# A change to a kernel

A Trainium2 kernel in Tile. Each change is traced through the code before it is run; then its result is given, and at the end why.

## The inputs

From the reference program:

~~~python
D_MODEL = 1024
BATCH = 1
SEQ = 256
DEPTH = 2
HEAD_DIM = 64
N_HEADS_A = 8
N_HEADS_B = 8
N_HEADS_C = 8
N_HEADS_D = 8
MOBA_BLOCK = 256
MOBA_TOPK = 3
MOBA_Q_CHUNK = 32
DILATED_BRANCHES = ((128, 1), (512, 4), (2048, 16))
Q_BLOCK = 128
MLA_Q_RANK = 256
MLA_KV_RANK = 256
MLA_NOPE_DIM = 64
MLA_ROPE_DIM = 32
MLA_V_DIM = 64
ROPE_THETA = 10000.0
REL_BUCKETS = 32
REL_MAX_DIST = 2048
D_FF = 2816
CONV_WIDTH = 3
NORM_EPS = 1e-6
N_EVEN = (DEPTH + 1) // 2
N_ODD = DEPTH // 2
AB_IN = 3 * HEAD_DIM * (N_HEADS_A + N_HEADS_B)
AB_OUT = HEAD_DIM * (N_HEADS_A + N_HEADS_B)
CD_IN = MLA_Q_RANK + MLA_KV_RANK + MLA_ROPE_DIM + 3 * HEAD_DIM * N_HEADS_D
CD_OUT = MLA_V_DIM * N_HEADS_C + HEAD_DIM * N_HEADS_D
N_META = 16
EPS = 1e-6
A_HEADS = 4
A_HEAD_DIM = 64
A_WIDTH = A_HEADS * A_HEAD_DIM
A_DECAY_RANK = 64
A_ICLR_RANK = 64
A_GATE_RANK = 128
A_GN_EPS = 64e-5
A_DECAY_SCALE = 0.6065306597126334
A_TOTAL = 3 * A_WIDTH + 2 * A_DECAY_RANK + 2 * A_ICLR_RANK + A_GATE_RANK
def setup_inputs(seed=0):
    out = dict(first_inputs(seed))
    for name, value in second_inputs(seed + 1).items():
        if name != "x":
            out[name + "_2"] = value
    return out
def setup_inputs(seed=0):
    import zlib
    import numpy as np
    out = dict(_drawn_inputs(seed))
    spreads = {}
    factors = {'mla_q_norm_g': 8.0,
     'ffn_conv_b': 2.738,
     'rw_gn_g_2': 5.429,
     'rw_gn_b_2': 5.88,
     'gl_norm_g_2': 5.336,
     'norm2_g_2': 3.317,
     'final_g_2': 2.76}
    for name, (base, spread) in spreads.items():
        noise = np.random.default_rng([zlib.crc32(name.encode()), seed]).standard_normal(out[name].shape)
        drawn = base * np.exp(spread * noise) if base else spread * noise
        out[name] = jnp.asarray(drawn.astype(out[name].dtype))
    for name, factor in factors.items():
        out[name] = (out[name] * factor).astype(out[name].dtype)
    return out
~~~

## The kernel

This version passes the check below. Parts that the changes do not touch are left out, as marked.

~~~python
import numpy as np
L, S, D, KD = 272, 256, 1024, 8
FF, FFE, NE, CAP = 2816, 1408, 16, 34
def _c(a):
    return np.ascontiguousarray(a)
def _cols(v):
    return np.asarray(v).reshape(-1, 128).T
def _slab(w):
    k, n = w.shape
    return w.reshape(k // 128, 128, n).transpose(1, 0, 2)
def _chunks(w, groups):
    return np.concatenate([_slab(w[:, g]).reshape(128, -1) for g in groups], axis=1)
# ... lines 13 to 38 left out
    return _c(np.concatenate(arrs, axis=1))
def constants():
# ... lines 41 to 64 left out
    oh = np.zeros((32, 384), f32)
    ok = (d >= 0) & (d < S)
    oh[_t5_bucket(np.maximum(d, 0)), np.arange(384)] = ok
    base_a = np.where(ok, 0.0, -1e30)
    mult = (d <= 128).astype(int) + ((d % 4 == 0) & (d <= 512)) + ((d % 16 == 0) & (d <= 2048))
# ... lines 70 to 89 left out
    for dd in range(2):
        f = (lambda a, b: a < b) if dd == 0 else (lambda a, b: a > b)
        g = (lambda a, b: a <= b) if dd == 0 else (lambda a, b: a >= b)
        parts = [g(pq, q64), f(pq, q64)]
# ... lines 94 to 103 left out
    for n in range(5):
        items.append((f"lv{n}", np.where(rev, lv[n, 1], lv[n, 0])))
    items.append(("id32", r32 == q[None]))
    t = np.arange(320)
    items.append(("gs", np.tile(np.concatenate([t % 64 != 0, t % 64 != 63]), (128, 1))))
    out["cst_2"] = _pack(C2, items)
    return out
# ... lines 111 to 117 stand in the diff
    A["xT"] = _c(_slab(_c(x.T)).reshape(128, -1))
    A["metaT"] = _c(_slab(_c(I["meta_2"].T)).reshape(128, -1))
    A["cT"] = _c(_cols(I["c"][0]))
    A["relT"] = _c(I["rel_bias"].T)
    v = []
    for l in range(2):
        v += [_cols(I["ada_b"][l]), _cols(I["mix_pre_g"][l]), _cols(I["mix_post_g"][l]), _cols(I["ffn_pre_g"][l]),
              _cols(I["ffn_post_g"][l])]
        v += [_cols(I["ffn_conv_w"][l][j]) for j in range(3)] + [_cols(I["ffn_conv_b"][l])]
    v += [_cols(I["mla_q_norm_g"][0]), _cols(I["mla_kv_norm_g"][0])]
    A["vec1"] = _c(np.concatenate(v, 1))
    v = []
    for l in range(2):
        g64 = np.asarray(I["gl_norm_g_2"][l])
        v += [_cols(I["norm1_g_2"][l]), _cols(I["rw_shift_2"][l][0]), _cols(I["rw_shift_2"][l][1])]
        v += [_cols(I["rw_w0_2"][l][d]) for d in range(2)] + [_cols(I["rw_a0_2"][l][d]) for d in range(2)]
        v += [_cols(I[n][l]) for n in ("rw_k_k_2", "rw_k_a_2", "rw_r_k_2", "rw_gn_g_2", "rw_gn_b_2", "df_subln_g_2")]
        v += [_cols(I["gl_gate_b_2"][l][d]) for d in range(2)] + [np.concatenate([g64, g64])[:, None]]
        v += [_cols(I["norm2_g_2"][l])]
    v += [_cols(I["final_g_2"])]
    A["vec2"] = _c(np.concatenate(v, 1))
    A["dlam"] = _c(np.broadcast_to(np.asarray(I["df_lam_2"]).reshape(1, 512), (128, 512)))
    sw = []
    for l in range(2):
        gate = np.zeros((128, 256), np.float32)
        for d in range(2):
# ... lines 144 to 150 stand in the diff
    w = lambda n: np.asarray(I[n])[0]
    A["ab_in"] = _c(w("ab_w_in").reshape(8, 128, 6, 512).transpose(2, 1, 0, 3).reshape(6, 128, 4096))
    A["ab_out"] = _c(w("ab_w_out").reshape(8, 128, 2, 512).transpose(2, 1, 0, 3).reshape(2, 128, 4096))
    A["cd_out"] = _c(w("cd_w_out").reshape(8, 128, 2, 512).transpose(2, 1, 0, 3).reshape(2, 128, 4096))
    ci = w("cd_w_in")
    main = np.concatenate([ci[:, :512], ci[:, 544:]], 1)
    A["cd_in"] = _c(main.reshape(8, 128, 4, 512).transpose(2, 1, 0, 3).reshape(4, 128, 4096))
    A["cd_kr"] = _c(_slab(np.concatenate([ci[:, 512:544], ci[:, 528:544], ci[:, 512:528]], 1)).reshape(128, 512))
    uq = w("mla_w_uq").reshape(256, 8, 96)
    uq = np.concatenate([uq, uq[:, :, 80:96], uq[:, :, 64:80]], 2).reshape(256, 1024)
    A["uqkv"] = _c(np.concatenate([_slab(uq).reshape(128, -1), _slab(w("mla_w_ukv")).reshape(128, -1)], 1))
    up = np.asarray(I["ffn_w_up"])
# ... lines 163 to 170 left out
    A["w_in2"] = _c(np.stack([_chunks(np.asarray(I["w_in_2"][l]), W2_GROUPS) for l in range(2)]))
    A["w_out2"] = _c(np.asarray(I["w_out_2"]).reshape(2, 8, 128, 2, 512)[:, MIX_ORDER].transpose(0, 3, 2, 1, 4)
                     .reshape(2, 2, 128, 4096))
    eg = [_r(0, 512), _r(512, 1024), _r(1024, 1408)]
    for n in ("1", "3"):
        e = np.asarray(I[f"e_w{n}_2"]).reshape(2, NE, 8, 128, FFE).transpose(0, 1, 3, 2, 4)
        o = np.empty((2, NE, 128, 8 * FFE), np.float32)
        off = 0
        for g in eg:
            m = 8 * len(g)
            o[..., off:off + m] = e[..., g].reshape(2, NE, 128, m)
            off += m
# ... lines 183 to 188 stand in the diff
WA = 3.0
WB = 2.0
TURNS = 1
DW = 1
SQ = 4
LAG = 4
LT = 1
# ... lines 196 to 219 left out
OP = mybir.AluOpType
AX = mybir.AxisListType
EPS = 1e-6
# ... lines 223 to 246 left out
        for _ in range(TURNS * len(self.q)):
# ... lines 248 to 259 left out
        if gen is not None and gen in self.q:
            self.q.remove(gen)
            self.q.appendleft(gen)
        while self.q and (gen is None or gen in self.q):
# ... lines 264 to 267 left out
class Kit:
    def __init__(self, ctx, tc, A, O):
        self.tc, self.nc, self.A, self.O, self.ctx = tc, tc.nc, A, O, ctx
# ... lines 271 to 274 left out
        self.ps = ctx.enter_context(tc.tile_pool(name="ps", bufs=8, space=bass.MemoryType.PSUM))
# ... lines 276 to 280 left out
        self.ident = self.cst("ident")
        self.ones = self.cst("ones")
# ... lines 283 to 287 left out
    def cst(self, name):
        o, n = CA[name]
        return self.ca[:, o:o + n]
    def bank(self, name="bank"):
        return self.ps.tile([128, 512], F32, name=name, tag="bank")
    def load(self, src, n=4096):
# ... lines 294 to 297 left out
        self.last = self.nc.sync.dma_start(out=t[:, :n], in_=src)
        return t
    def mm(self, out, lhsT, rhs, start=True, stop=True):
        self.nc.tensor.matmul(out, lhsT, rhs, start=start, stop=stop, skip_group_check=True)
    def mm3(self, out, a, b, start=True, stop=True):
        self.mm(out, a[0], b[0], start, False)
        self.mm(out, a[0], b[1], False, False)
        self.mm(out, a[1], b[0], False, stop)
# ... lines 306 to 313 left out
    def units(self, thunks, ahead=1):
        todo, ready = deque(thunks), deque()
        while todo or ready:
            while todo and len(ready) <= ahead:
                src = todo.popleft()()
                ready.append(self.split(src, src.shape[1]))
            yield ready.popleft()
    def cols(self, src, ms, nk=KD, width=512):
# ... lines 322 to 327 left out
    def rows(self, src):
        box = []
        def one(i):
            if not box:
                box.append(self.load(src))
            return box[0].rearrange("p (k n) -> p k n", k=KD)[:, 2 * i:2 * i + 2]
        return [lambda i=i: one(i) for i in range(4)]
    def tr(self, out, in_, n=None):
        k = in_.shape[0]
        self.nc.tensor.transpose(out, in_, self.ident[:k, :k] if n is None else n)
    def tr_mm(self, out, in_, n):
        self.mm(out, in_, n)
    def rstd(self, ps_cols, n, scale, eps=EPS):
        nc = self.nc
        v = self.tiny.tile([128, 24], F32, name="rv")
        nc.vector.tensor_scalar(v[:, :n], ps_cols, scale, eps, op0=OP.mult, op1=OP.add)
# ... lines 344 to 349 stand in the diff
    T0 = 16
    two = lambda t: (t[0], t[1])
    with ExitStack() as cx:
        K.hl = cx.enter_context(tc.tile_pool(name="hl1", bufs=HL1))
# ... lines 354 to 356 left out
        v1 = P1.tile([128, A["vec1"].shape[1]], F32, name="v1")
# ... lines 358 to 360 left out
        work = cx.enter_context(tc.tile_pool(name="wk1", bufs=1))
# ... lines 362 to 389 left out
        def need(l, third):
            g = ADA.get((l, third))
            if g is not None and (l, third) not in MOD:
                if g in fill.q:
                    fill.finish(g)
                else:
                    for _ in g:
                        pass
# ... lines 398 to 402 left out
            return t
        def gate_gain(l, g, s, name):
# ... lines 405 to 430 stand in the diff
                nc.vector.scalar_tensor_tensor(t, x[:, k, T0:], gs[:, k:k + 1], bc, op0=OP.mult, op1=OP.mult)
                nc.scalar.activation(hT[0][:, k], t, AF.Identity, bias=sh[:, k:k + 1])
# ... lines 433 to 440 left out
        def post_norm(st, z, last=False):
            fill(100.0)
            with tc.high_priority(offset=HP1):
                bc = scale_of(st)
                st = K.bank()
                for p in range(4):
                    zs = z[:, 2 * p:2 * p + 2]
                    nc.vector.tensor_tensor(zs, zs, bc[:, None, :].to_broadcast([128, 2, S]), op=OP.mult)
# ... lines 449 to 456 stand in the diff
        def fm(us, hT, emit, n=4, nk=KD):
            for i in range(0, n, 2):
                ps = K.bank()
                if i == 0:
                    w = [next(us), next(us)]
                    for k in range(nk):
                        for a in range(2):
                            K.mm3(ps[:, a * S:a * S + S], (w[a][0][:, k], w[a][1][:, k]), (hT[0][:, k], hT[1][:, k]),
                                  k == 0 and a == 0, k == nk - 1)
                    yield 0.654 * nk
# ... lines 467 to 519 left out
        def pv_heads(h, pr, v, heads, hh, o_ps):
            nk = h + 1
# ... lines 522 to 567 left out
        def even_mixer(hT, oT, cy, bias):
            P = cy.enter_context(tc.tile_pool(name="even", bufs=1))
# ... lines 570 to 601 left out
        def odd_mixer(hT, oT, cy, c1v):
            P = cy.enter_context(tc.tile_pool(name="odd", bufs=1))
# ... lines 604 to 626 left out
            def stick_b(h, G, zs, az):
                m, nk = G * 128, h + 1
# ... lines 629 to 637 left out
            def stick_c(h, js, hh, at, o_ps):
                nk, G = h + 1, len(js)
# ... lines 640 to 651 left out
            def mla_projs():
# ... lines 653 to 655 left out
                def wu(f):
                    if not wbox:
                        wbox.append(K.load(A["uqkv"]))
# ... lines 659 to 663 left out
                                      [:, :, 512 * g:512 * g + 512]) for g in range(2)]
                us = K.units(th)
# ... lines 666 to 675 stand in the diff
                        nc.vector.tensor_scalar(cr[:, c], pv[:, m], v1[:, og + c:og + c + 1], None, op0=OP.mult)
                yield from fm(us, hT, emit)
                w = next(us)
# ... lines 679 to 690 stand in the diff
                nc.vector.tensor_tensor(kf[64:96], t1[:, 0:1].to_broadcast([32, 8, S]),
                                        t1[:, 1:2].to_broadcast([32, 8, S]), op=OP.add)
                yield None
                bc = K.bank()
# ... lines 695 to 701 stand in the diff
                    nc.scalar.activation(cn[0][:, c], cr[:, c], AF.Copy)
                    nc.vector.tensor_tensor(cn[1][:, c], cr[:, c], cn[0][:, c].bitcast(F32), op=OP.subtract)
                yield None
                cq = [t[:, 0:2] for t in cn]
                for g in range(2):
                    w = next(us)
                    for i in range(2):
                        ps = K.bank()
                        for m in range(2):
                            c0 = 256 * i + 128 * m
                            for k in range(2):
                                K.mm3(ps[:, m * S:m * S + S], (w[0][:, k, c0:c0 + 128], w[1][:, k, c0:c0 + 128]),
                                      (cq[0][:, k], cq[1][:, k]), k == 0, k == 1)
                        pv = ps.rearrange("p (m t) -> p m t", m=2)
                        gs = slice(4 * g + 2 * i, 4 * g + 2 * i + 2)
# ... lines 717 to 725 left out
                for c0 in (0, 64):
                    src = ukv(wbox[0])[:, :, :, c0:c0 + 64]
# ... lines 728 to 759 left out
            def z_of(i):
                h, js = STEPS[i]
                G = len(js)
# ... lines 763 to 802 left out
        def conv_ffn(l, hT, gp, cy):
            P = cy.enter_context(tc.tile_pool(name="ffn", bufs=1))
# ... lines 805 to 807 left out
            NC_ = 22
# ... lines 809 to 838 left out
            gs = {}
# ... lines 840 to 883 left out
            last = [(next(us), gs.pop(c)) for c in range(NC_ - LT, NC_)]
# ... lines 885 to 891 left out
        def bias_table(BP, BG, BD):
# ... lines 893 to 900 left out
            gs = BG.tile([16, 384], F32, name="gs")
# ... lines 902 to 907 left out
            src = bass.AP(tensor=ap.tensor, offset=ap.offset, ap=[[1, 128], [384, 16], [1, 256]])
            return hk, src
        for l in range(2):
            with ExitStack() as cm:
# ... lines 912 to 914 left out
                with ExitStack() as cy:
                    MIXW[0] = cy.enter_context(tc.tile_pool(name="mixw", bufs=4))
                    K.widen(cy, f"wm{l}", (EXM0, 0)[l])
                    if l == 0:
                        BP = cy.enter_context(tc.tile_pool(name="bpre", bufs=1))
                        BD = cy.enter_context(tc.tile_pool(name="bdr", bufs=1, space=bass.MemoryType.DRAM))
                        with tc.tile_pool(name="bg", bufs=1) as BG:
# ... lines 922 to 924 left out
                    if l == 0:
                        nst = K.bank()
# ... lines 927 to 929 left out
                    with tc.high_priority(offset=HP1):
                        bc = scale_of(nst)
# ... lines 932 to 949 left out
                src = A["ab_out" if l == 0 else "cd_out"]
                us = K.units(K.cols(src[0], range(4)) + K.cols(src[1], range(4)))
                fill.add(ADA[l, 2])
                nst = out_proj(us, oT, gp, cm.enter_context(tc.tile_pool(name="zp", bufs=1)))
            tap(f"xm{l}", x)
            with ExitStack() as cy:
# ... lines 956 to 959 left out
                with tc.high_priority(offset=HP1):
                    bc = scale_of(nst)
# ... lines 962 to 964 left out
                pre_norm(hT, bc, gs_f, MOD[l, 1][:, 8:16])
                nst = conv_ffn(l, hT, gp_f, cy)
                if l == 0:
                    fill.add(ADA[1, 1])
            tap(f"xf{l}", x)
# ... lines 970 to 980 stand in the diff
    DEC = 0.6065306597126334
    with ExitStack() as c2x:
        P2 = c2x.enter_context(tc.tile_pool(name="p2", bufs=1))
        v2 = P2.tile([128, A["vec2"].shape[1]], F32, name="v2")
# ... lines 985 to 988 left out
        def derive(l, T):
# ... lines 990 to 1000 left out
            ls = T.tile([128, 2, 64], F32, name="lsc")
            for i in range(2):
                nc.vector.tensor_tensor_reduce(ls[:, i], dl[:, 128 * i:128 * i + 64], dl[:, 128 * i + 64:128 * i + 128],
# ... lines 1004 to 1011 left out
            return hw, oma, lam, sbl, sc_
# ... lines 1013 to 1020 stand in the diff
            b = K.bank()
            for t, r, n, c0 in TT3:
                K.tr(b[:, c0:c0 + n], col(t, r).to_broadcast([n, 128]), K.ident if t < 2 else K.ident[96:128, 96:128])
            return b[:, 0:L]
        def bcast_pair(pool, cols):
            w = pool.tile([128, 3, 2, 64], F32, name="bcw")
            nc.vector.tensor_copy(w, cols[:, :, :, None].to_broadcast([128, 3, 2, 64]))
            b = K.bank()
            for t, r, n, c0 in TT3:
                K.tr(b[:, c0:c0 + n], w[r, t].rearrange("p a b -> p (a b)"), K.ident if t < 2 else K.ident[96:128, 96:128])
            return b[:, 0:L]
        def proj(w, c0, n, uT, width):
            ps = K.bank()
            for k in range(KD):
# ... lines 1035 to 1041 stand in the diff
                nc.scalar.activation(dst[0][:, k], t, AF.Copy)
                (nc.gpsimd if k % 3 == 1 else nc.vector).tensor_tensor(dst[1][:, k], t, dst[0][:, k].bitcast(F32),
                                                                        op=OP.subtract)
        def proj3(w, n, uT):
            ps = K.bank()
            for k in range(KD):
                K.mm3(ps[:n, :L], (w[0][:, k], w[1][:, k]), (uT[0][:, k], uT[1][:, k]), k == 0, k == KD - 1)
            return ps
        def mixer(l, mixT, cm, nst):
            H = [slice(0, 64), slice(64, 128)]
            ch = lambda t: t.rearrange("p (c t) -> p c t", t=64)
            c5 = lambda t: t.rearrange("p (c n) -> p c n", c=5)
            M = cm.enter_context(tc.tile_pool(name="mx", bufs=1))
            c2 = M.tile([128, CONST["cst_2"].shape[1]], F32, name="c2")
            nc.sync.dma_start(out=c2, in_=A["cst_2"])
            sw = M.tile([128, 1024], F32, name="sw")
# ... lines 1058 to 1062 left out
            P = cm.enter_context(tc.tile_pool(name="mxp", bufs=1))
# ... lines 1064 to 1068 left out
            gate = P.tile([128, 2, L], F32, name="gate")
# ... lines 1070 to 1083 left out
            def project(R, U, DF, box):
                uT = [U.tile([128, KD, L], F32R, name=f"u{i}") for i in range(2)]
# ... lines 1086 to 1094 left out
                nts = R.tile([128, 3, L], F32, name="nts", tag="SK0")
# ... lines 1096 to 1184 left out
                for hp in range(2):
                    nc.vector.tensor_scalar(kk[:, hp, :L], kT[:, hp, :L], vec(l, "kk", 1, hp), None, op0=OP.mult)
                    sq = R.tile([128, L], F32, name="sqh", tag="og")
# ... lines 1188 to 1194 left out
                for hp in range(2):
                    bc = bcast_pair(R, kr_[:, :12].rearrange("p (t c) -> p t c", t=3)[:, :, 2 * hp:2 * hp + 2])
# ... lines 1197 to 1213 left out
            def directed(R, d, hp, rT, kT, kk, wd, ad, kds):
# ... lines 1215 to 1233 left out
                last = 63 if d == 0 else 0
# ... lines 1235 to 1261 left out
            def gla_decay(R, gq, gk, gad):
                f5 = five(R)
                la, ab = [f5[0], f5[2]], [f5[3], f5[4]]
# ... lines 1265 to 1276 left out
                for d in range(2):
# ... lines 1278 to 1285 left out
                    last = 63 if d == 0 else 0
# ... lines 1287 to 1303 left out
            def chains(R, hp, ob, W_):
# ... lines 1305 to 1329 left out
                T = tl("T", [10, 32], 2)
# ... lines 1331 to 1354 left out
                for lv in range(1, 5):
# ... lines 1356 to 1378 left out
                    T = Tn
# ... lines 1380 to 1382 left out
                ab = [(2, 3), (1, 0)]
# ... lines 1384 to 1472 left out
            def close(R, hp, ob):
# ... lines 1474 to 1487 left out
                bc = bcast_pair(R, r[:, :6].rearrange("p (t c) -> p t c", t=3))
# ... lines 1489 to 1492 left out
            def gla(G):
# ... lines 1494 to 1554 left out
                for hp in range(3):
                    if hp < 2:
# ... lines 1557 to 1568 left out
                        sq = G.tile([128, L], F32, name="gab", bufs=2)
                        nc.scalar.activation(sq, og[:, hp], AF.Square)
                    if hp > 0:
                        h = hp - 1
                        bc = bcast_pair(G, rs[h][:, :6].rearrange("p (t c) -> p t c", t=3))
# ... lines 1574 to 1582 left out
            def diff(E, box):
# ... lines 1584 to 1640 left out
                def sums(h):
                    st = K.bank()
                    sq = E.tile([128, L], F32, name="dsq")
                    nc.scalar.activation(sq, og[:, h], AF.Square)
                    for t, t0 in enumerate((0, 128, 144)):
                        K.mm(st[:, t:t + 1], sq[:, t0:t0 + 128], K.ones[:, 0:1])
                    return K.rstd(st[:, :3], 3, 1.0 / 128)
                def scaled(h, r):
                    bc = bcast_tok(lambda t, p: r[p, t:t + 1], 128)
# ... lines 1650 to 1652 left out
                work = items + ["end"]
# ... lines 1654 to 1683 left out
            with ExitStack() as cr:
                R = cr.enter_context(tc.tile_pool(name="rw", bufs=1))
# ... lines 1686 to 1689 left out
                with ExitStack() as cu:
# ... lines 1691 to 1693 left out
                    U = cu.enter_context(tc.tile_pool(name="mxu", bufs=1))
# ... lines 1695 to 1698 left out
                    fill.finish(box["others"])
                    K.hl = None
# ... lines 1701 to 1707 stand in the diff
                def w_out(c0, n, k0, nk):
                    def f():
                        if not slabs:
# ... lines 1711 to 1783 stand in the diff
                nc.vector.tensor_tensor(aff_s, lv, m[:, :, None].to_broadcast([128, 3, 16]), op=OP.subtract)
                nc.scalar.activation(aff_s, aff_s, AF.Exp)
                s = X.tile([128, 3], F32, name="rsum")
                nc.vector.tensor_reduce(s, aff_s, axis=AX.X, op=OP.add)
                nc.vector.reciprocal(s, s)
                nc.vector.tensor_tensor(aff_s, aff_s, s[:, :, None].to_broadcast([128, 3, 16]), op=OP.mult)
                pa = K.bank()
                K.tr(pa[0:16, 0:128], aff_s[:, 0])
# ... lines 1792 to 1806 stand in the diff
                    src = affT if rnd == 0 else wk
                    nc.vector.max(t8, src)
                    if rnd < 4:
# ... lines 1810 to 1815 stand in the diff
                nc.vector.tensor_tensor_scan(cq, one, gt, 0.0, op0=OP.mult, op1=OP.add)
                nc.vector.tensor_scalar(eq, affT, v34, None, op0=OP.is_equal)
# ... lines 1818 to 1860 stand in the diff
                    w1 = K.load(A["ew1"][l, e, :, off:off + 8 * n], 8 * n)
# ... lines 1862 to 1864 left out
                    for k in range(KD):
                        for i, w in enumerate((w1, w3)):
                            K.mm(pu[64 * i:64 * i + CAP, :n], xs[:, e // 4 % 2, k, CAP * (e % 4):CAP * (e % 4) + CAP], w[:, k * n:(k + 1) * n], start=k == 0,
                                 stop=k == KD - 1)
                    hb = hid[turn[0] % 3]
                    turn[0] += 1
                    nc.scalar.activation(hb[0:CAP, :n], pu[0:CAP, :n], AF.Copy)
                    nc.vector.tensor_copy(hb[64:64 + CAP, :n], pu[64:64 + CAP, :n])
                    pt = K.bank()
                    nf = n // 128
                    for f in range(nf):
                        K.tr(pt[:, 128 * f:128 * f + 128], hb[:, 128 * f:128 * f + 128])
                    pv = pt[:, :n].rearrange("p (f c) -> p f c", f=nf)
# ... lines 1878 to 1883 stand in the diff
                    for f in range(n):
                        for i in range(2):
                            K.mm(py[64 * i:64 * i + CAP, :], hT[:, f0 + f], w[:, f * 1024 + 512 * i:f * 1024 + 512 * i + 512],
                                 start=f0 + f == 0, stop=f0 + f == 10)
                ys = Y.tile([128, 512], F32, name="ys")
                nc.scalar.activation(ys[0:CAP], py[0:CAP], AF.Copy)
                nc.vector.tensor_copy(ys[64:64 + CAP], py[64:64 + CAP])
                for k in range(KD):
                    i = k // 4
                    r = slice(64 * i, 64 * i + CAP)
                    pc = K.bank()
# ... lines 1895 to 1903 stand in the diff
                one_expert(e)
            return nst
# ... lines 1906 to 1918 stand in the diff
                K.widen(ce, f"wx2{l}", EXTRA2)
                K.turn = 0
                tap(f"hm{l}", x)
                st = experts(l, ce, mixT, swr, st)
            tap(f"he{l}", x)
# ... lines 1924 to 1930 stand in the diff
                if k % 4 == 3:
# ... lines 1932 to 1935 left out
        K = Kit(ctx, tc, A, O)
        quiet = lambda name, t: None
        second_block(K, quiet, first_block(K, quiet))
def kernel(**inputs):
    import concourse.bacc as bacc
    from concourse.bass_utils import run_bass_kernel_spmd
    nc = bacc.Bacc("TRN2", target_bir_lowering=False, num_devices=1)
    arrays = {f"in_{k}": v for k, v in prep({k: np.asarray(v) for k, v in inputs.items()}).items()}
    A = {k[3:]: nc.dram_tensor(k, v.shape, F32, kind="ExternalInput").ap() for k, v in arrays.items()}
# ... lines 1945 to 1950 left out
~~~

## The check

Each version is built for the chip and then run in the instruction-level simulator with its race detector on. The run must end, and the outputs must be finite and agree with the reference within bounds. A version can fail by a data race, a semaphore race, a deadlock, NaN or inf, wrong values, a read of memory that it has not written, or a refusal by the build. The simulator fills memory that was never written with NaN and refuses most reads of bytes that still belong to an earlier tile. Tile gives a tile its slot at its first write; tiles of one tag take their slots in the order in which the code first writes them, while other ready work may be reordered; a deadlock over slots is found when the kernel is built. The race detector takes semaphore waits and drains, with what follows from them, as order. Queue order serves between TensorE's matmuls and transposes, except in the row-tile case below; on another engine it does not order a compute instruction's write after an earlier compute instruction's read, whatever the distance. It also counts as data races, when nothing orders them, two engines on one PSUM bank and 32-partition quadrant, reads included; two matmuls from different row tiles of one tiling mode into one bank and quadrant; and two Pool instructions in which different Q7 cores both read or both write the same 16 partitions, the cores being counted from each operand's start partition. A wait on an engine's compute instruction covers its earlier compute instructions. Most reads of SBUF or PSUM bytes last written under another tensor's name are refused, padding included.

## Change 1, to the kernel above

~~~diff
--- before.py
+++ after.py
@@ -111,7 +111,7 @@
 CONST = constants()
 V1 = dict(ada=0, mpre=48, mpost=56, fpre=64, fpost=72, cw=80, cb=212, n=256)
 V2 = dict(n1=0, sh=8, w0=26, a0=30, kk=34, ka=36, rk=38, gng=40, gnb=42, sub=44, gb=45, gn=47, n2=48, n=56)
-SW = dict(wup=0, aup=256, gup=512, gate=768, router=1024, n=1152)
+SW = dict(wup=0, aup=256, gup=512, gate=768, router=1024, sel=1168, n=1184)
 def prep(I):
     A = dict(CONST)
     x = np.asarray(I["x"])[0]
@@ -144,7 +144,8 @@
             gate[16 * d:16 * d + 16, 128 * d:128 * d + 128] = I["gl_gate_up_2"][l][d]
         sw.append(np.concatenate([np.asarray(I["rw_w_up_2"][l]).reshape(128, 256),
                                   np.asarray(I["rw_a_up_2"][l]).reshape(128, 256), I["rw_g_up_2"][l], gate,
-                                  _slab(np.asarray(I["router_2"][l])).reshape(128, -1)], 1))
+                                  _slab(np.asarray(I["router_2"][l])).reshape(128, -1), np.zeros((128, 16), np.float32),
+                                  np.tile(np.eye(32, 16, dtype=np.float32), (4, 1))], 1))
     A["sw"] = _c(np.stack(sw))
     A["ada"] = _c(np.asarray(I["ada_w"]).reshape(2, 4, 2, 128, 3, 2048).transpose(0, 4, 1, 3, 2, 5)
                   .reshape(2, 3, 4, 128, 4096))
@@ -183,6 +184,7 @@
         A[f"ew{n}"] = o
     A["ew2"] = _c(np.asarray(I["e_w2_2"]).reshape(2, NE, 11, 128, D).transpose(0, 1, 3, 2, 4))
     return A
+OX = 4
 FD = 3.0
 FG = 0.1
 FB = 0.1
@@ -344,6 +346,15 @@
         r = self.tiny.tile([128, 24], F32, name="rr")
         nc.gpsimd.tensor_tensor(r[:, :n], v[:, :n], self.cst("half")[:, :n], op=OP.pow)
         return r
+    def add_squares(self, st, k, sq):
+        j = 32 * (k % 4)
+        self.mm(st[j:j + 32, :sq.shape[1]], self.ones[:, 0:32], sq, start=k < 4, stop=k >= 4)
+    def token_sums(self, st, tiles, g4):
+        self.nc.scalar.activation(g4, st[:, :g4.shape[1]], AF.Copy)
+        out = self.bank()
+        for t, t0 in enumerate(tiles):
+            self.mm(out[:, t:t + 1], g4[:, t0:t0 + 128], self.ones[:, 0:1], start=t == 0)
+        return out
 def first_block(K, tap):
     tc, nc, A, fill = K.tc, K.nc, K.A, K.fill
     x = K.x
@@ -405,26 +416,25 @@
             t = P1.tile([128, KD], F32, name=name)
             nc.vector.tensor_tensor(t, s, vec(l, g, 8), op=OP.mult)
             return t
-        def sums(st, sq, first, last):
-            for h in range(2):
-                K.mm(st[:, h:h + 1], sq[:, 128 * h:128 * h + 128], K.ones[:, 0:1], start=first and h == 0, stop=last)
         def spread(r):
             bc = K.bank()
             for h in range(2):
                 K.tr(bc[:, 128 * h:128 * h + 128], r[:, h:h + 1].to_broadcast([128, 128]), K.ident)
             return bc[:, 0:S]
+        def squares():
+            return work.tile([128, 2, S], F32, name="sq2", bufs=SQ)
         def pair_sums(st, p, src, dve=False):
-            sq = work.tile([128, 2, S], F32, name="sq2", bufs=SQ)
+            sq = squares()
             if dve:
                 nc.vector.tensor_tensor(sq, src, src, op=OP.mult)
             else:
                 nc.scalar.activation(sq, src, AF.Square)
             for i in range(2):
-                sums(st, sq[:, i], p == i == 0, p == 3 and i == 1)
+                K.add_squares(st, 2 * p + i, sq[:, i])
         def x_pair(p):
             return x[:, 2 * p:2 * p + 2, T0:]
         def scale_of(st):
-            return spread(K.rstd(st[:, 0:2], 2, 1.0 / D))
+            return spread(K.rstd(K.token_sums(st, (0, 128), squares()[:, 0])[:, 0:2], 2, 1.0 / (32 * D)))
         def pre_norm(hT, bc, gs, sh):
             for k in range(KD):
                 t = work.tile([128, S], F32, name="h0", bufs=3)
@@ -449,8 +459,8 @@
                     (nc.vector if p % 2 == 1 else nc.gpsimd).tensor_tensor(x_pair(p), x_pair(p), zs, op=OP.add)
                     if last:
                         for k in (2 * p, 2 * p + 1):
-                            sq = work.tile([128, 2, S], F32, name="sq2", bufs=SQ).rearrange("p a b -> p (a b)")[:, :L]
-                            square_sums(K, sq, st, k, k == 0, k == KD - 1)
+                            sq = squares().rearrange("p a b -> p (a b)")[:, :L]
+                            square_sums(K, sq, st, k)
                     else:
                         pair_sums(st, p, x_pair(p))
             return st
@@ -666,10 +676,9 @@
                 og = 2 * V1["n"]
                 cr = WO.tile([128, 4, S], F32, name="cr")
                 sq = []
-                st = K.bank("mst")
                 def emit(i, ps):
                     pv = ps.rearrange("p (m t) -> p m t", m=2)
-                    sq.append(work.tile([128, 2, S], F32, name="sq2", bufs=SQ))
+                    sq.append(squares())
                     nc.scalar.activation(sq[i], pv, AF.Square)
                     for m in range(2):
                         c = 2 * i + m
@@ -679,12 +688,15 @@
                 kp = K.bank()
                 for k in range(KD):
                     K.mm3(kp[:64, :S], (w[0][:, k], w[1][:, k]), (hT[0][:, k], hT[1][:, k]), k == 0, k == 7)
+                p4, st = K.bank(), K.bank()
                 for c in range(4):
-                    for h in range(2):
-                        K.mm(st[:, 2 * (c // 2) + h:2 * (c // 2) + h + 1], sq[c // 2][:, c % 2, 128 * h:128 * h + 128],
-                             K.ones[:, 0:1], start=c == 0 and h == 0, stop=c % 2 == 1)
+                    K.mm(p4[32 * c:32 * c + 32, :S], K.ones[:, 0:32], sq[c // 2][:, c % 2])
+                g4 = squares()[:, 0]
+                nc.scalar.activation(g4, p4[:, :S], AF.Copy)
+                for h in range(2):
+                    K.mm(st[:, 2 * h:2 * h + 2], g4[:, 128 * h:128 * h + 128], K.cst("hb"), start=h == 0)
                 yield 4.0
-                r = K.rstd(st[:, 0:4], 4, 1.0 / 256)
+                r = K.rstd(st[:, 0:4], 4, 1.0 / (32 * 256))
                 t1 = WO.tile([32, 2, S], F32, name="kr1", bufs=1)
                 nc.vector.tensor_tensor(t1[:, 0], kp[0:32, :S], rope[0:32], op=OP.mult)
                 nc.vector.tensor_tensor(t1[:, 1], kp[32:64, :S], rope[32:64], op=OP.mult)
@@ -695,7 +707,7 @@
                 for part in range(2):
                     for h in range(2):
                         c = 2 * part + h
-                        K.tr(bc[:, 128 * c:128 * c + 128], r[:, c:c + 1].to_broadcast([128, 128]), K.ident)
+                        K.tr(bc[:, 128 * c:128 * c + 128], r[:, 2 * h + part:2 * h + part + 1].to_broadcast([128, 128]), K.ident)
                 for c in range(4):
                     b = bc[:, S * (c // 2):S * (c // 2) + S]
                     nc.vector.tensor_tensor(cr[:, c], cr[:, c], b, op=OP.mult)
@@ -970,11 +982,9 @@
         fill.finish()
         K.hl = None
         return nst
-def square_sums(K, sq, st, k, first, last):
-    nc = K.nc
-    nc.scalar.activation(sq, K.x[:, k], AF.Square)
-    for t, t0 in enumerate((0, 128, 144)):
-        K.mm(st[:, t:t + 1], sq[:, t0:t0 + 128], K.ones[:, 0:1], start=first and t == 0, stop=last)
+def square_sums(K, sq, st, k):
+    K.nc.scalar.activation(sq, K.x[:, k], AF.Square)
+    K.add_squares(st, k, sq)
 def second_block(K, tap, st=None):
     tc, nc, A, fill = K.tc, K.nc, K.A, K.fill
     x = K.x
@@ -1013,8 +1023,8 @@
         lam_init = lambda l: 0.8 - 0.6 * math.exp(-0.3 * l)
         with tc.tile_pool(name="p2d", bufs=1) as T2:
             derived = [derive(l, T2) for l in range(2)]
-        def token_scale(st):
-            r = K.rstd(st[:, 0:3], 3, 1.0 / D)
+        def token_scale(st, g4):
+            r = K.rstd(K.token_sums(st, (0, 128, 144), g4)[:, 0:3], 3, 1.0 / (32 * D))
             return bcast_tok(lambda t, p: r[p, t:t + 1], 128)
         TT3 = ((0, slice(0, 128), 128, 0), (1, slice(0, 128), 128, 128), (2, slice(96, 128), 32, 240))
         def bcast_tok(col, width):
@@ -1035,7 +1045,7 @@
                 K.mm(ps[:n, :L], w[:, k * width + c0:k * width + c0 + n], uT[:, k], start=k == 0, stop=k == KD - 1)
             return ps
         def norm_split(nts, gcols, dst, st):
-            bc = token_scale(st)
+            bc = token_scale(st, nts[:, 0])
             for k in range(KD):
                 t = nts[:, k % 3]
                 nc.vector.scalar_tensor_tensor(t, x[:, k], gcols[:, k:k + 1], bc, op0=OP.mult, op1=OP.mult)
@@ -1701,7 +1711,9 @@
                 E = cr.enter_context(tc.tile_pool(name="fi", bufs=1))
                 K.hl = cr.enter_context(tc.tile_pool(name="hl3", bufs=2))
                 mh, ml = (E.tile([128, 7, L], F32R, name=n) for n in ("mh", "ml"))
-                def halves(k, i):
+                SLOT = [1, 0, 1, 2, 3, 4, 5, 6]
+                def halves(k):
+                    i = SLOT[k]
                     nc.scalar.activation(mh[:, i], mixT[:, k], AF.Copy)
                     nc.vector.tensor_tensor(ml[:, i], mixT[:, k], mh[:, i].bitcast(F32), op=OP.subtract)
                 slabs = []
@@ -1711,73 +1723,72 @@
                             slabs.extend(K.load(A["w_out2"][l, h]) for h in range(2))
                         return slabs[c0 // 512].rearrange("p (k n) -> p k n", k=KD)[:, k0:k0 + nk, c0 % 512:c0 % 512 + n]
                     return f
-                us = K.units([w_out(256 * i, 256, k0, nk) for k0, nk in ((0, 4), (4, 3)) for i in range(4)]
-                             + [w_out(512 * h, 512, 7, 1) for h in range(2)])
-                def add_out(ks):
-                    for i in range(4):
+                us = K.units([w_out(256 * i, 256, 0, 4) for i in range(4)] + [w_out(256 * i, 256, 4, 3) for i in range(OX)]
+                             + [w_out(256 * i, 256, 7, 1) for i in range(OX)]
+                             + [w_out(256 * i, 256, 4, 4) for i in range(OX, 4)])
+                def add_out(ks, parts, st=None):
+                    for i in parts:
                         w = next(us)
                         for m in (2 * i, 2 * i + 1):
                             ps = K.bank()
                             c = slice(128 * (m % 2), 128 * (m % 2) + 128)
                             for n, k in enumerate(ks):
-                                K.mm3(ps[:, :L], (w[0][:, n, c], w[1][:, n, c]), (mh[:, k - 1], ml[:, k - 1]), n == 0,
+                                s_ = SLOT[k]
+                                K.mm3(ps[:, :L], (w[0][:, n, c], w[1][:, n, c]), (mh[:, s_], ml[:, s_]), n == 0,
                                       n == len(ks) - 1)
                             nc.vector.tensor_tensor(x[:, m], x[:, m], ps[:, :L], op=OP.add)
+                            if st is not None:
+                                square_sums(K, E.tile([128, L], F32, name="gab", bufs=2), st, m)
                             yield 0.35 * len(ks)
                 def out_first():
                     yield from box["diff"]
                     for k in (2, 3, 4, 5):
-                        halves(k, k - 1)
+                        halves(k)
                     yield 0.0
-                    yield from add_out((2, 3, 4, 5))
+                    yield from add_out((2, 3, 4, 5), range(4))
                     yield from gg
                     for k in (6, 7, 1):
-                        halves(k, k - 1)
+                        halves(k)
                     yield 0.0
-                    yield from add_out((6, 7, 1))
+                    yield from add_out((6, 7, 1), range(OX))
                 gg = fill.add(gla(E))
                 fill.add(out_first())
                 ob1 = K.bank("yacc")
                 weave([chains(R, 0, ob1, WB), close(R, 1, ob0)])
                 weave([close(R, 0, ob1)])
                 fill.finish()
-                halves(0, 0)
+                halves(0)
                 st = K.bank()
-                for h in range(2):
-                    w = next(us)
-                    for m in range(4 * h, 4 * h + 4):
-                        ps = K.bank()
-                        c = slice(128 * (m % 4), 128 * (m % 4) + 128)
-                        K.mm3(ps[:, :L], (w[0][:, 0, c], w[1][:, 0, c]), (mh[:, 0], ml[:, 0]))
-                        nc.vector.tensor_tensor(x[:, m], x[:, m], ps[:, :L], op=OP.add)
-                        square_sums(K, E.tile([128, L], F32, name="gab", bufs=2), st, m, m == 0, m == 7)
+                for _ in add_out((0,), range(OX), st):
+                    pass
+                for _ in add_out((6, 7, 1, 0), range(OX, 4), st):
+                    pass
                 K.hl = None
             return st
         def experts(l, ce, uT, swr, st):
             E = ce.enter_context(tc.tile_pool(name="ex", bufs=1))
             hid = [E.tile([128, 512], F32, name=f"hid{i}") for i in range(3)]
-            for t in hid:
-                nc.vector.memset(t, 0.0)
             utok = E.tile([128, 2, D], F32, name="utok")
-            utl = E.tile([16, D], F32, name="utl")
+            utl = E.tile([128, 256], F32, name="utl")
             aff_s = E.tile([128, 3, 16], F32, name="aff")
             affT = E.tile([16, L], F32, name="affT")
             slT = E.tile([16, L], F32, name="slT")
             oh = E.tile([128, 3, NE, CAP], F32, name="oh")
             with ExitStack() as ct:
                 X = ct.enter_context(tc.tile_pool(name="exr", bufs=1))
-                bc = token_scale(st)
+                bc = token_scale(st, X.tile([128, L], F32, name="g4"))
                 lt = K.bank()
                 for k in range(KD):
                     nc.vector.scalar_tensor_tensor(uT[:, k], x[:, k], vec(l, "n2", 8)[:, k:k + 1], bc, op0=OP.mult,
                                                    op1=OP.mult)
-                    K.mm(lt[0:16, :L], swr[:, 16 * k:16 * k + 16], uT[:, k], start=k == 0, stop=k == KD - 1)
+                    j = 32 * (k % 4)
+                    K.mm(lt[j:j + 32, :L], swr[:, 16 * k:16 * k + 32], uT[:, k], start=k < 4, stop=k >= 4)
                 tap(f"u2{l}", uT)
-                ls = X.tile([16, L], F32, name="rls")
-                nc.scalar.activation(ls, lt[0:16, :L], AF.Copy)
+                ls = X.tile([128, L], F32, name="rls")
+                nc.scalar.activation(ls, lt[:, :L], AF.Copy)
                 lg = K.bank()
                 for t, t0 in enumerate((0, 128, 144)):
-                    K.tr(lg[:, 16 * t:16 * t + 16], ls[:, t0:t0 + 128])
+                    K.mm(lg[:, 16 * t:16 * t + 16], ls[:, t0:t0 + 128], swr[:, 144:160], start=t == 0)
                 lv = lg[:, 0:48].rearrange("p (t e) -> p t e", t=3)
                 m = X.tile([128, 3], F32, name="rm")
                 nc.vector.tensor_reduce(m, lv, axis=AX.X, op=OP.max)
@@ -1792,15 +1803,18 @@
                 K.tr(pa[0:16, 128:256], aff_s[:, 1])
                 K.tr(pa[0:16, 240:272], aff_s[96:128, 2], K.ident[96:128, 96:128])
                 nc.scalar.activation(affT, pa[0:16, :L], AF.Copy)
+                pl = K.bank()
                 for q in range(2):
-                    pus = [K.bank() for _ in range(3)]
+                    pus = [K.bank() for _ in range(2)]
                     for k in range(4):
-                        kk_ = 4 * q + k
-                        for t, n in ((0, 128), (1, 128), (2, 16)):
-                            K.tr(pus[t][:n, 128 * k:128 * k + 128], uT[:, kk_, 128 * t:128 * t + n])
-                    nc.scalar.activation(utok[:, 0, 512 * q:512 * q + 512], pus[0], AF.Copy)
-                    nc.scalar.activation(utok[:, 1, 512 * q:512 * q + 512], pus[1], AF.Copy)
-                    nc.scalar.activation(utl[:, 512 * q:512 * q + 512], pus[2][0:16], AF.Copy)
+                        for t in range(2):
+                            K.tr(pus[t][:, 128 * k:128 * k + 128], uT[:, 4 * q + k, 128 * t:128 * t + 128])
+                    for t in range(2):
+                        nc.scalar.activation(utok[:, t, 512 * q:512 * q + 512], pus[t], AF.Copy)
+                for k in range(KD):
+                    j = 32 * (k % 4)
+                    K.tr_mm(pl[j:j + 32, 128 * (k // 4):128 * (k // 4) + 128], uT[:, k, 240:272], K.ident)
+                nc.scalar.activation(utl, pl[:, 0:256], AF.Copy)
                 wk = X.tile([16, L], F32, name="wk")
                 t8 = X.tile([16, 8], F32, name="t8")
                 for rnd in range(5):
@@ -1810,6 +1824,10 @@
                         nc.vector.match_replace(wk, t8, src, -1.0)
                 v34 = t8[:, 1:2]
                 gt, eq, cq = (X.tile([16, L], F32, name=n) for n in ("rgt", "req", "rcq"))
+                slz = X.tile([16, 4, 2, 16], F32, name="slz")
+                nc.gpsimd.memset(slz, 0.0)
+                for t in hid:
+                    nc.gpsimd.memset(t, 0.0)
                 one = X.tile([16, L], F32, name="rone")
                 nc.gpsimd.memset(one, 1.0)
                 nc.vector.tensor_scalar(gt, affT, v34, None, op0=OP.is_gt)
@@ -1818,43 +1836,37 @@
                 nc.vector.tensor_tensor_scan(slT, one, eq, cq[:, L - 1:L], op0=OP.mult, op1=OP.add)
                 nc.vector.tensor_tensor(slT, slT, eq, op=OP.mult)
                 nc.vector.copy_predicated(slT, gt.bitcast(I32), cq)
+                nc.gpsimd.tensor_copy(slz[:, :, 1], slT[:, None, 256:272].to_broadcast([16, 4, 16]))
                 ps = K.bank()
                 K.tr(ps[:, 0:16], slT[:, 0:128])
                 K.tr(ps[:, 16:32], slT[:, 128:256])
-                K.tr(ps[0:16, 32:48], slT[:, 256:272])
+                K.tr(ps[:, 32:48], slz.rearrange("p a b n -> p (a b n)"))
                 io = K.cst("iota")
                 sl_ = X.tile([128, 3, 16], F32, name="st")
-                nc.vector.tensor_copy(sl_[:, 0:2], ps[:, 0:32].rearrange("p (t e) -> p t e", t=2))
-                nc.vector.tensor_copy(sl_[0:16, 2], ps[0:16, 32:48])
+                nc.vector.tensor_copy(sl_, ps[:, 0:48].rearrange("p (t e) -> p t e", t=3))
                 for g in range(4):
                     gs = slice(4 * g, 4 * g + 4)
-                    for t, n in ((0, 128), (1, 128), (2, 16)):
-                        nc.vector.tensor_tensor(oh[:n, t, gs], io[:n, None, :].to_broadcast([n, 4, CAP]),
-                                                sl_[:n, t, gs, None].to_broadcast([n, 4, CAP]), op=OP.is_equal)
+                    for t in range(3):
+                        nc.vector.tensor_tensor(oh[:, t, gs], io[:, None, :].to_broadcast([128, 4, CAP]),
+                                                sl_[:, t, gs, None].to_broadcast([128, 4, CAP]), op=OP.is_equal)
             Y = ce.enter_context(tc.tile_pool(name="exw", bufs=2))
             xs = uT.rearrange("p k n -> p (k n)").rearrange("p (g k n) -> p g k n", g=2, k=KD)
             widths = (512, 512, 384)
             def gather(g):
                 for k0, n in ((0, 3), (3, 3), (6, 2)):
                     pg = K.bank()
+                    hot = [oh[:, t, 4 * g:4 * g + 4].rearrange("p e c -> p (e c)") for t in range(3)]
                     for k in range(n):
-                        o = pg[:, 136 * k:136 * k + 136]
-                        for t, m in ((0, 128), (1, 128), (2, 16)):
-                            src = utok[:, t] if t < 2 else utl
-                            K.mm(o, src[:, 128 * (k0 + k):128 * (k0 + k) + 128],
-                                 oh[:m, t, 4 * g:4 * g + 4].rearrange("p e c -> p (e c)"), start=t == 0, stop=t == 2)
+                        for t in range(2):
+                            K.mm(pg[:, 136 * k:136 * k + 136], utok[:, t, 128 * (k0 + k):128 * (k0 + k) + 128], hot[t],
+                                 start=t == 0, stop=False)
+                    for k in range(n):
+                        j, o = 32 * ((k0 + k) % 4), 128 * ((k0 + k) // 4)
+                        K.mm(pg[:, 136 * k:136 * k + 136], utl[j:j + 32, o:o + 128], hot[2][j:j + 32], start=False)
                     nc.scalar.activation(xs[:, g % 2, k0:k0 + n], pg[:, :136 * n].rearrange("p (k n) -> p k n", k=n), AF.Copy)
             turn = [0]
             nst = K.bank("nst")
             def one_expert(e):
-                sp = K.bank()
-                K.mm(sp[:, :L], K.ident[0:16, e:e + 1].to_broadcast([16, 128]), slT)
-                ap = K.bank()
-                K.mm(ap[:, :L], K.ident[0:16, e:e + 1].to_broadcast([16, 128]), affT)
-                ab = Y.tile([128, L], F32, name="ab")
-                nc.scalar.activation(ab, ap[:, :L], AF.Copy)
-                pe = Y.tile([128, L], F32, name="pe")
-                nc.vector.scalar_tensor_tensor(pe, sp[:, :L], K.cst("iotap"), ab, op0=OP.is_equal, op1=OP.mult)
                 hT = Y.tile([128, 11, CAP], F32, name="hT")
                 off = 0
                 for j, n in enumerate(widths):
@@ -1878,6 +1890,14 @@
                     sl = Y.tile([128, 4, CAP], F32, name="sl")
                     nc.scalar.activation(sl[:, :nf], pv[:, :, 0:CAP], AF.Silu)
                     nc.vector.tensor_tensor(hT[:, 4 * j:4 * j + nf], sl[:, :nf], pv[:, :, 64:64 + CAP], op=OP.mult)
+                sp = K.bank()
+                K.mm(sp[:, :L], K.ident[0:16, e:e + 1].to_broadcast([16, 128]), slT)
+                ap = K.bank()
+                K.mm(ap[:, :L], K.ident[0:16, e:e + 1].to_broadcast([16, 128]), affT)
+                ab = Y.tile([128, L], F32, name="ab")
+                nc.scalar.activation(ab, ap[:, :L], AF.Copy)
+                pe = Y.tile([128, L], F32, name="pe")
+                nc.vector.scalar_tensor_tensor(pe, sp[:, :L], K.cst("iotap"), ab, op0=OP.is_equal, op1=OP.mult)
                 py = K.bank()
                 for f0, n in ((0, 4), (4, 4), (8, 3)):
                     w = K.load(A["ew2"][l, e, :, f0:f0 + n].rearrange("p f n -> p (f n)"), n * 1024)
@@ -1895,9 +1915,9 @@
                     K.mm(pc[:, :L], ys[r, 128 * (k % 4):128 * (k % 4) + 128], pe[r])
                     nc.vector.tensor_tensor(x[:, k], x[:, k], pc[:, :L], op=OP.add)
                     if e == NE - 1 and k > 0:
-                        square_sums(K, Y.tile([128, L], F32, name="nsq"), nst, k - 1, k == 1, False)
+                        square_sums(K, Y.tile([128, L], F32, name="nsq"), nst, k - 1)
                 if e == NE - 1:
-                    square_sums(K, Y.tile([128, L], F32, name="nsq"), nst, KD - 1, False, True)
+                    square_sums(K, Y.tile([128, L], F32, name="nsq"), nst, KD - 1)
             for e in range(NE):
                 if e % 4 == 0:
                     gather(e // 4)
@@ -1906,13 +1926,13 @@
         if st is None:
             st = K.bank()
             for k in range(KD):
-                square_sums(K, P2.tile([128, L], F32, name="nsq"), st, k, k == 0, k == KD - 1)
+                square_sums(K, P2.tile([128, L], F32, name="nsq"), st, k)
         for l in range(2):
             with ExitStack() as ce:
                 MT = ce.enter_context(tc.tile_pool(name="mt", bufs=1))
                 mixT = MT.tile([128, KD, L], F32, name="mixT")
-                swr = MT.tile([128, 128], F32, name="swr")
-                nc.sync.dma_start(out=swr, in_=A["sw"][l, :, 1024:1152])
+                swr = MT.tile([128, 160], F32, name="swr")
+                nc.sync.dma_start(out=swr, in_=A["sw"][l, :, SW["router"]:])
                 with ExitStack() as cq:
                     st = mixer(l, mixT, cq, st)
                 tap(f"mix{l}", mixT)
@@ -1924,7 +1944,7 @@
         with ExitStack() as cf:
             F = cf.enter_context(tc.tile_pool(name="fin", bufs=1))
             o = F.tile([128, KD, S], F32, name="o")
-            bc = token_scale(st)
+            bc = token_scale(st, F.tile([128, L], F32, name="g4"))
             for k in range(KD):
                 nc.vector.scalar_tensor_tensor(o[:, k], x[:, k, 16:], v2[:, 2 * V2["n"] + k:2 * V2["n"] + k + 1],
                                                bc[:, 16:], op0=OP.mult, op1=OP.mult)
~~~

### Trace

1. The hunks in order.
 - `SW` and `prep`: the `sw` rows grow from 1152 to 1184 columns: router 1024:1152, zeros 1152:1168, `np.eye(32, 16)` repeated four times at 1168:1184. `OX = 4`.
 - `Kit`: new `add_squares` (32 output rows at `32 * (k % 4)`) and `token_sums` (copy to `g4`, then column sums in a new bank).
 - First block: `sums` removed, `squares()` uses tag `sq2`, `scale_of` uses `token_sums`.
 - MLA norms: banks `p4`, `st`, tile `g4`, constant `hb`, columns of `r` reordered.
 - `square_sums` calls `add_squares`; `token_scale` takes a `g4`, and `norm_split` passes it `nts[:, 0]`.
 - Output projection: `SLOT`, `halves(k)`, `add_out(ks, parts, st)`.
 - Experts: `utl` [128,256], router over four quadrants, `pl`, `slz`, hidden memsets moved to Pool, full `oh`, new order in `gather`, `pe` built later in `one_expert`.
 - Callers: `swr` [128,160], `g4` in pools `exr` and `fin`.

2. `add_squares`: does `start=k < 4` cover every quadrant once? k=0 gives j=0, start; k=1 gives j=32, start; k=3 gives j=96, start; k=4 gives j=0, add; k=7 gives j=96, stop. The Trainium skill's PSUM page says that `first_mm` clears the bank only on the quadrants written, so k=1 leaves quadrant 0 alone. The contraction is always 128 rows, so only column tiles differ. This closes.

3. `token_sums`: each quadrant has 32 equal rows holding two chunks' sums. Summing 128 rows gives 32 times the total, and the callers use `1.0 / (32 * D)`. The output starts at t=0 only; columns 1 and 2 find clear bits and overwrite. `st[:, :g4.shape[1]]` is 256 wide in the first block and 272 in the second, and the squares handed to the second block are 272 wide through `[:, :L]`. All 128 partitions are written by the four quadrants before the copy.

4. Slots of `sq2`: the MLA path holds `sq[0]`, `sq[1]` and then `g4`, three of `SQ = 4`. Its squares are read by matmuls traced before the `g4` copy. No cycle shows.

5. MLA mapping: c=0,1 land in partitions 0:64 and c=2,3 in 64:128. With `hb` as half indicators, column `2h + part` holds 32 times the sum, scaled by `1/(32 * 256)`, and the reader uses `r[:, 2 * h + part]`. The definition of `hb` is in left-out lines; the printed indices agree with that reading.

6. Output projection: `SLOT` gives k=1 slot 0, k=2 slot 1, k=7 slot 6, and k=0 slot 1. Does k=0 overwrite live k=2 halves? `halves(0)` comes after `fill.finish()`, so all k=2 readers are traced before it and the tile dependencies hold the write. Units: four for (0,4), four for (4,3), four for (7,1), then `range(4, 4)`, which is empty. The calls consume 4+4+4+0 in that order. The last call, over ks (6, 7, 1, 0), is empty as well.

7. Router: k=0 uses `swr` 0:32 and k=7 uses 112:144, whose last 16 columns are the zeros. Rows 16:32 of each quadrant hold a neighbour's product, finite, and the selector's zero rows drop it. `swr[:, 144:160]` is global 1168:1184, the identity blocks. `lg` starts only at t=0, and its 48 columns are all written.

8. Token tail: `uT[:, k, 240:272]` as stationary operand gives 32 rows by 128 columns. k=0 goes to rows 0:32, columns 0:128; k=4 goes to the same rows, columns 128:256; k=7 goes to rows 96:128. The second start in a quadrant clears bits, not data, and each of these products is complete in one matmul. `utl` row j+r is therefore token 240+r, and every one of its 256 columns is written.

9. `slz`: flat index 32a+16b+n. With b=1, row 32a+16+n is token 256+n, matching step 8. With b=0 the rows are memset zeros, so tokens 240:256 are not counted twice provided that iota excludes 0, which the use of zero for unselected tokens already requires. The transpose has 16 input rows and 128 output rows; all of `ps[:, 0:48]` is written. `oh` is written on all partitions and all t. Space: `utl` falls from 4096 to 1024 bytes per partition, against `g4` 1088 bytes and `slz` 512 bytes, so growth is no concern.

10. Hidden tiles: the Pool memsets precede every expert. `gather` has yet to be run; `pe` moved later keeps its operands `slT`, `affT` and its reader after it. No operand on Pool lies in PSUM.

11. `gather(0)`, first group k0=0, n=3, one bank `pg`. First loop: k=0 writes columns 0:136 with t=0 start and t=1 add; k=1 writes 136:272 with a start; k=2 writes 272:408 with a start. Do the later starts disturb k=0? All three lie in one 2 KiB bank (408 × 4 = 1632 bytes) and in all four quadrants. The start of k=1 clears the bits of columns 0:136, and the start of k=2 clears those of 0:272. The data stay. The second loop then issues `start=False` at columns 0:136, where the bits are clear: the tail overwrites the sum over tokens 0:255. The same holds for k=1. Only k=2 adds. In the old order each k finished its three terms before the next start, which was sound. The new order gives finite but wrong expert inputs, on every schedule.

12. Same loop, row side. The tail's operands are `utl[j:j + 32, o:o + 128]` and `hot[2][j:j + 32]`: contraction 32, output 128 rows. k=0 has j=0, k=1 has j=32, k=2 has j=64. These are three different row tiles of one 32-row tiling mode, all writing `pg`, all four quadrants. For k0=3 the j values are 96, 0, 32; for k0=6 they are 64, 96. Does anything order them? They are adjacent matmuls on TensorE with disjoint columns and no wait on another engine between. The Trainium skill's PSUM page says that different row tiles may not access one bank at once, that software must synchronise them, and that disjoint columns do not help. Tile gives two TensorE instructions queue order only, which does not serve across row tiles. The check names this pair as a data race.

13. Other uses of partial rows: the transposes from rows 96:128 into `b` and `pa` follow 128- or 16-row operands, not another row tile offset of a 32-row mode in the case of `b`. In `pa`, the full-height `aff_s` transposes precede a single 32-row one. In `one_expert`, `ys[r]` uses separate `pc` banks. None of these repeats the pattern of step 12.

14. Weighing: two faults sit in `gather`. The cleared bits give wrong numbers, seen when outputs are compared. The row-tile conflict is between consecutive instructions in the first gather, present on every schedule, and the race detector meets it while the run is still going. The forecast is a data race in `pg` from the `utl[j:j + 32]` matmuls, ahead of the wrong values that would follow.

Verdict before the run: it fails with a data race (chance of passing: 3 in 100).

### Result

The version failed with a data race.

~~~text
PsumBankConflict: PSUM bank conflict (core 0): PE WRITE(bank_11718) and the earlier PE WRITE(bank_11718) both use PSUM bank 0, partitions 0-31, and nothing orders them: the earlier instruction is PE instruction #7394 and engine PE is only synchronized with PE instructions through #7387. PSUM collision: two Tensor Engine matmuls from different row tiles (stationary operands at SBUF partitions 0 and 32, tiling mode 32x128) write the same PSUM bank quadrant (partitions 0-127 and 0-127) without ordering. The PE array runs different row tiles of one tiling mode concurrently; on trn2 this is NRT error 1004 (PSUM_COLLISION) at 4 or more fp32 columns per matmul and silently wrong sums at 1-2 columns.
Prior Instruction I-11725 :  PE Matmult wait:S[Activation_49]>=788 out=[dt.float32@bank_11718_set:[[512, 128], [1, 136]]] in=[dt.float32@oh_11579_set+1088:[[1632, 32], [1, 136]], dt.float32@utl_11575_set:[[256, 32], [1, 128]]] start_tensor_calc=False stop_tensor_calc=True tile_size=(32, 128) tile_position=(0, 0) 
Current Instruction I-11726 :  PE Matmult out=[dt.float32@bank_11718_set+136:[[512, 128], [1, 136]]] in=[dt.float32@oh_11579_set+53312:[[1632, 32], [1, 136]], dt.float32@utl_11575_set+8192:[[256, 32], [1, 128]]] start_tensor_calc=False stop_tensor_calc=True tile_size=(32, 128) tile_position=(32, 0) 
~~~

## Trying a fix

Steps 12 and 11. I-11725 and I-11726 are the `utl` tails of k=0 and k=1 in `bank_11718`, columns 0 and +136, row tiles 0 and 32. A repair needs one row tile per bank, as k and k+4 allow, and one start per bank.

~~~diff
--- before.py
+++ after.py
@@ -1854,15 +1854,18 @@
             widths = (512, 512, 384)
             def gather(g):
-                for k0, n in ((0, 3), (3, 3), (6, 2)):
+                hot = [oh[:, t, 4 * g:4 * g + 4].rearrange("p e c -> p (e c)") for t in range(3)]
+                xq = xs[:, g % 2].rearrange("p (i q) n -> p i q n", q=4)
+                for q in range(4):
                     pg = K.bank()
-                    hot = [oh[:, t, 4 * g:4 * g + 4].rearrange("p e c -> p (e c)") for t in range(3)]
-                    for k in range(n):
+                    j = 32 * q
+                    for i in range(2):
+                        c = 128 * (q + 4 * i)
                         for t in range(2):
-                            K.mm(pg[:, 136 * k:136 * k + 136], utok[:, t, 128 * (k0 + k):128 * (k0 + k) + 128], hot[t],
-                                 start=t == 0, stop=False)
-                    for k in range(n):
-                        j, o = 32 * ((k0 + k) % 4), 128 * ((k0 + k) // 4)
-                        K.mm(pg[:, 136 * k:136 * k + 136], utl[j:j + 32, o:o + 128], hot[2][j:j + 32], start=False)
-                    nc.scalar.activation(xs[:, g % 2, k0:k0 + n], pg[:, :136 * n].rearrange("p (k n) -> p k n", k=n), AF.Copy)
+                            K.mm(pg[:, 136 * i:136 * i + 136], utok[:, t, c:c + 128], hot[t],
+                                 start=i == 0 and t == 0, stop=False)
+                    for i in range(2):
+                        K.mm(pg[:, 136 * i:136 * i + 136], utl[j:j + 32, 128 * i:128 * i + 128], hot[2][j:j + 32],
+                             start=False)
+                    nc.scalar.activation(xq[:, :, q], pg[:, :272].rearrange("p (i n) -> p i n", i=2), AF.Copy)
             turn = [0]
             nst = K.bank("nst")
~~~

Each bank now receives tails from one row tile only, and a reused bank waits for its ScalarE copy. The only start opens the bank; the second chunk finds clear bits and overwrites, and both tails add. The gather takes four banks instead of three, each freed by its copy, so a slot deadlock is unlikely. The strided `xq` destination covers all eight chunks. The remaining risk is a value fault elsewhere in the change that the early stop hid, such as the unprinted `hb`. Chance of passing: 86 in 100.

The patched version passed the check.

The pass bears out the forecast: one row tile per bank removes the reported race, and a single start removes the fault of step 11; no chip ran it. The cleared-bits fault never ran alone. "A repair needs one row tile per bank" and "one start per bank" go too far: ordering the tails of different row tiles would also end the race, and issuing each chunk's tail before the next start would also keep its sum. Given up: tails from different row tiles no longer stand next to each other.

## Why change 1 failed

The deciding rule stands in the message and on the Trainium skill's PSUM page: different row tiles of one tiling mode may not write one bank and quadrant without ordering, even at disjoint columns. The earlier kernel was protected by `utl` of 16 rows read from partition 0, so every tail used the same row tile. A chip would be harmed too: error 1004 at this width, by the message and that page.

The trace in hindsight. The forecast was right, and by the real cause: step 12 decided it and predicted the adjacent pair that the message names. Step 11's cleared-bits fault also holds by the code and the PSUM page, but no run shows it alone; the patched version does not have it. Step 13 is loose where it says "128- or 16-row operands": the operands before the 32-row transposes in `b` and `pa` all have 128 rows, and its conclusion stands. Step 5 rested on the left-out definition of `hb`, and step 9 on the left-out `iota`; the failing run does not settle these, while the pass of the patched version, which leaves them alone, supports both.

To carry over. When a change takes contractions from row slices that start at different partitions, list for each PSUM bank and quadrant the row tiles of one tiling mode that write it and what orders them, since disjoint columns do not separate row tiles. When the terms are also reordered, recount which `start` clears the bank's written-bits before each later addition.
